# A change to a kernel

A Trainium2 kernel in Tile. Each change is traced through the code before it is run; then its result is given, and at the end why.

## The inputs

From the reference program:

~~~python
D_MODEL = 1024
BATCH = 1
SEQ = 256
DEPTH = 2
CTX_LEN = 256
GRID_W = 64
HEAD_DIM = 64
ATTN_W = D_MODEL // 2
N_HEADS = ATTN_W // HEAD_DIM
Q_PER_KV = 4
KV_HEADS = N_HEADS // Q_PER_KV
KV_W = KV_HEADS * HEAD_DIM
POOL_W = D_MODEL // 2
POOL_WINDOWS = (2, 4, 8, 16)
POOL_GROUPS = len(POOL_WINDOWS)
POOL_GW = POOL_W // POOL_GROUPS
N_BRANCH = 3
BRANCH_W = 512
WINDOW = 128
BLOCK = 128
D_FF = 128 * ((8 * D_MODEL // 3 + 127) // 128)
ROPE_THETA = 10000.0
EPS = 1e-6
NEG = -1e30
SM_SCALE = HEAD_DIM ** -0.5
IN_SPLITS = (POOL_W, ATTN_W, KV_W, KV_W, ATTN_W, KV_W, KV_W)
IN_W = sum(IN_SPLITS)
kernel_name = "hybrid_pool_window_global_gqa_dit"
_drawn_inputs = setup_inputs
def setup_inputs(seed: int = 0) -> dict:
    key = jax.random.key(seed)
    ks = jax.random.split(key, 24)
    f32 = jnp.float32
    nrm = lambda k, shp, s: jax.random.normal(k, shp, f32) * s
    D = D_MODEL
    return {
        "x": nrm(ks[0], (BATCH, SEQ, D), 1.0),
        "c": nrm(ks[1], (BATCH, D), 1.0),
        "ctx": nrm(ks[2], (BATCH, CTX_LEN, D), 1.0),
        "c_ctx": nrm(ks[3], (D,), 1.0),
        "w_mod": nrm(ks[4], (DEPTH, D, 6 * D), 0.5 * D ** -0.5),
        "b_mod": nrm(ks[5], (DEPTH, 6 * D), 0.02),
        "norm1_g": 1.0 + nrm(ks[6], (DEPTH, D), 0.02),
        "norm2_g": 1.0 + nrm(ks[7], (DEPTH, D), 0.02),
        "w_in": nrm(ks[8], (DEPTH, D, IN_W), D ** -0.5),
        "w_pool_grp": nrm(ks[9], (DEPTH, POOL_GROUPS, POOL_GW, POOL_GW), POOL_GW ** -0.5),
        "pool_scale": 1.0 + nrm(ks[10], (DEPTH, POOL_W), 0.02),
        "win_sink": nrm(ks[11], (DEPTH, N_HEADS), 0.5),
        "q_norm_g": 1.0 + nrm(ks[12], (DEPTH, HEAD_DIM), 0.02),
        "k_norm_g": 1.0 + nrm(ks[13], (DEPTH, HEAD_DIM), 0.02),
        "w_branch": nrm(ks[14], (DEPTH, N_BRANCH, BRANCH_W, D), BRANCH_W ** -0.5),
        "w_gate": nrm(ks[15], (DEPTH, N_BRANCH, D, D), D ** -0.5),
        "b_gate": nrm(ks[16], (DEPTH, N_BRANCH, D), 0.02),
        "w_out": nrm(ks[17], (DEPTH, D, D), D ** -0.5),
        "w_ff_gate": nrm(ks[18], (DEPTH, D, D_FF), D ** -0.5),
        "w_ff_val": nrm(ks[19], (DEPTH, D, D_FF), D ** -0.5),
        "conv_w": nrm(ks[20], (DEPTH, 3, D_FF), 3 ** -0.5),
        "conv_b": nrm(ks[21], (DEPTH, D_FF), 0.02),
        "w_ff_down": nrm(ks[22], (DEPTH, D_FF, D), D_FF ** -0.5),
        "final_g": 1.0 + nrm(ks[23], (D,), 0.02),
    }
def setup_inputs(seed=0):
    import zlib
    import numpy as np
    out = dict(_drawn_inputs(seed))
    spreads = {}
    factors = {'ctx': 2.704,
     'norm1_g': 8.0,
     'norm2_g': 6.483,
     'pool_scale': 8.0,
     'win_sink': 8.0,
     'q_norm_g': 8.0,
     'k_norm_g': 8.0,
     'b_gate': 8.0,
     'conv_b': 8.0,
     'final_g': 2.891}
    for name, (base, spread) in spreads.items():
        noise = np.random.default_rng([zlib.crc32(name.encode()), seed]).standard_normal(out[name].shape)
        drawn = base * np.exp(spread * noise) if base else spread * noise
        out[name] = __import__('jax').numpy.asarray(drawn.astype(out[name].dtype))
    for name, factor in factors.items():
        out[name] = (out[name] * factor).astype(out[name].dtype)
    return out
~~~

## The kernel

This version passes the check below. Parts that the changes do not touch are left out, as marked.

~~~python
from collections import deque
from contextlib import ExitStack
import concourse.bass as bass
import concourse.tile as tile
from concourse import mybir
from concourse.masks import make_identity
from concourse._compat import with_exitstack
F32 = mybir.dt.float32
F32R = mybir.dt.float32r
BF16 = mybir.dt.bfloat16
I32 = mybir.dt.int32
AF = mybir.ActivationFunctionType
ALU = mybir.AluOpType
AX = mybir.AxisListType
P = 128
D = 1024
KT = D // P
L = 256
HD = 64
NH = 8
DFF = 2816
FT = DFF // P
EPS = 1e-6
LAG = 12
SIDE, MORE, RAWS = 3.5, 5, 4
NF = ((1.8, 1.8), (2.6, 2.4))
# ... lines 27 to 34 stand in the diff
EARLY = 6
AT = (2, 9, 8, 1, 8, 22, 25)
@with_exitstack
def kernel_body(
    ctx: ExitStack,
    tc: tile.TileContext,
    x, c, ctx_in, c_ctx, w_mod, b_mod, norm1_g, norm2_g, w_in, w_pool_grp, pool_scale,
    win_sink, q_norm_g, k_norm_g, w_branch, w_gate, b_gate, w_out,
    w_ff_gate, w_ff_val, conv_w, conv_b, w_ff_down, final_g,
    cos_t, sin_t, tri_t, edge_t,
    out,
):
    nc = tc.nc
    act, dve, pe, pool_e = nc.scalar, nc.vector, nc.tensor, nc.gpsimd
    PS = bass.MemoryType.PSUM
    cst = ctx.enter_context(tc.tile_pool(name="cst", bufs=1))
    big = ctx.enter_context(tc.tile_pool(name="big", bufs=1))
    wp = ctx.enter_context(tc.tile_pool(name="wp", bufs=3))
# ... lines 53 to 59 left out
    def tmp(shape=(P, 512), name="tmp"):
        return tp.tile(list(shape), F32, tag="tmp", name=name)
# ... lines 62 to 67 left out
    def psT(shape=(P, 512), name="t"):
        return ps_t.tile(list(shape), F32, tag="t", name=name)
    def small(n, name="sm", bufs=1):
        return sp.tile([P, n], F32, tag=name, name=name, bufs=bufs)
    recent = deque(maxlen=LAG)
    def gate(ins, lag=LAG):
        if recent:
            tc.add_manual_dep(ins.ins, recent[max(0, len(recent) - lag)].ins.name,
                              mybir.DependencyInfo(mybir.DependencyClass.Sync, mybir.DependencyReason.DATA),
                              reason="paced by the products")
    ident = cst.tile([P, P], F32, name="ident")
    make_identity(nc, ident)
    identb = cst.tile([P, P], BF16, name="identb")
    dve.tensor_copy(identb, ident)
    ones = cst.tile([P, 1], F32, name="ones")
    dve.memset(ones, 1.0)
    cosT = cst.tile([P, 2, HD], F32, name="cosT")
    sinT = cst.tile([P, 2, HD], F32, name="sinT")
    edgeT = cst.tile([P, 4, 2, 8], F32, name="edgeT")
    sinkP = cst.tile([P, 2, NH], F32, name="sinkP")
    nsink = cst.tile([P, 2, NH], F32, name="nsink")
    triB = cst.tile([P, 2, P], BF16, name="triB")
    hH = [big.tile([P, 512], F32R, name=f"hH{k}") for k in range(KT)]
    hL = [big.tile([P, 512], F32R, name=f"hL{k}") for k in range(KT)]
    X = {}
    def new_x():
        t = big.tile([P, KT, 512], F32, tag="xs", name="xs")
        X["t"] = t
        X["k"] = [t[:, k] for k in range(KT)]
    st = ExitStack()
    sp0 = st.enter_context(tc.tile_pool(name="st", bufs=1))
    def rows_load(parts, name, eng):
        rows = sp0.tile([P, P], F32, name=f"rows_{name}")
        r0 = 0
        for ap in parts:
            n = ap.shape[0]
            gate(eng.dma_start(out=rows[r0:r0 + n, :], in_=ap))
            r0 += n
        return rows, r0, name
    def rows_turn(rows, r0, name):
        pt = psT((P, P), name=f"pt_{name}")
        pe.transpose(pt[:, :r0], rows[:r0, :], ident[:r0, :r0])
        t = cst.tile([P, r0], F32, name=f"cols_{name}")
        dve.tensor_copy(t, pt[:, :r0])
        return t
    def v128(ap):
        return ap.rearrange("(r p) -> r p", p=P)
    def load_a(l):
        return rows_load([v128(b_mod[l]), v128(norm1_g[l]), v128(norm2_g[l]),
                          b_gate[l].rearrange("i (r p) -> (i r) p", p=P), v128(pool_scale[l])], f"a{l}", pool_e)
    def load_b(l):
        return rows_load([conv_w[l].rearrange("i (r p) -> (i r) p", p=P), v128(conv_b[l])], f"b{l}", pool_e)
    crow = rows_load([v128(c[0]), v128(c_ctx)], "c", nc.sync)
    xn = []
    def load_x():
        for tt in range(4):
            src = x[0] if tt < 2 else ctx_in[0]
            t = sp0.tile([P, D], F32, name=f"xn{tt}")
            nc.sync.dma_start(out=t, in_=src[(tt % 2) * P:(tt % 2 + 1) * P, :])
            xn.append(t)
# ... lines 128 to 133 stand in the diff
                          reason="kept behind it on its engine")
    class Unit:
        def __init__(self, load, kt, cols, first=False):
# ... lines 137 to 142 stand in the diff
            else:
                self.raw = wp.tile([P, self.kt, self.cols], F32, tag="raw", name="raw", bufs=RAWS)
            self.load(self.raw)
            self.loaded = True
        def split(self):
            if self.first:
                self.H = sp0.tile([P, self.kt, self.cols], F32R, tag="wH0", name="wH0", bufs=4)
                self.L = sp0.tile([P, self.kt, self.cols], F32R, tag="wL0", name="wL0", bufs=4)
            else:
# ... lines 152 to 163 stand in the diff
    def split(H, Lo, src):
        act.activation(out=H, in_=src, func=AF.Copy)
# ... lines 166 to 173 stand in the diff
    def extend(steps):
        prog.extend(steps)
    def run_program():
        units, loads, seen = [], [], set()
        cur = 0
        for need, _ in prog:
            for u in need:
                u.uses += 1
# ... lines 182 to 188 stand in the diff
                        loads.append((cur, u))
        loads = [u for _, u in sorted(loads, key=lambda e: e[0])]
        nu, nl = len(units), len(loads)
        load_x()
        di = si = cur = 0
        live = [0, 0]
        def load_to(u):
            nonlocal di
            while not u.loaded:
                loads[di].dma()
                di += 1
        def split_to(n):
            nonlocal si
            while si < min(nu, n) and live[units[si].first] < 3 + units[si].first:
                load_to(units[si])
                units[si].split()
                live[units[si].first] += 1
                si += 1
        started = False
        for need, fn in prog:
            for u in need:
                if u.side:
# ... lines 211 to 217 stand in the diff
            if si < nu:
                load_to(units[min(nu - 1, si + MORE)])
            for u in need:
                u.uses -= 1
                if u.uses == 0:
                    u.H = u.L = u.raw = None
# ... lines 224 to 229 stand in the diff
    cs = cst.tile([P, 2, KT], F32, name="cs")
    csf = cs.rearrange("p s k -> p (s k)")
    dve.scalar_tensor_tensor(out=csf, in0=ct, scalar=1.0, in1=ccol, op0=ALU.add, op1=ALU.mult)
    dve.tensor_scalar(csf, csf, 0.5, None, op0=ALU.mult)
    csv = cs.rearrange("p s k -> p k s")
# ... lines 235 to 309 stand in the diff
            self.banks, self.pend = False, []
        def step(self):
            if self.pos < len(self.ops):
                prog.append(self.ops[self.pos])
                self.pos += 1
        def require(self, l, i):
            while self.pos < self.end[l, i]:
                self.step()
            prog.append(((), self.flush))
        def flush(self):
            fins, self.pend = self.pend, []
            for f in fins:
                f()
        def whole(self):
            while 0 < self.pos < len(self.ops) and self.open[self.pos - 1]:
                self.step()
        def switch(self, on):
            def fn():
                self.banks = on
            prog.append(((), fn))
        def op(self, need, fn, open_):
            self.ops.append((need, fn))
            self.open.append(open_)
        def mod(self, l, i):
            ns_ = 2 if l == 0 or i < 2 else 1
            for hf in range(2):
                S = {}
                for k in range(KT):
                    if k % 2 == 0:
                        c0 = i * D + hf * 512
                        u = unit(w_mod[l, k * P:(k + 2) * P, c0:c0 + 512], 2, 512)
                        u.side = True
                    self.op((u,), self.acc(S, ns_, k, u, [self.fin(S, l, i, hf, s) for s in range(ns_)]), k < KT - 1)
# ... lines 343 to 346 left out
        def acc(self, S, ns_, k, u, fins):
            def rows():
                return [md.tile([P, 512], F32, tag=f"ma{s}", name="ma") for s in range(ns_)]
            def fn():
                raw = u.raw[:, k % 2]
                if k == 0:
                    if not self.banks:
                        self.flush()
                    S["in"] = self.banks
                    S["a"] = [psS(name="mb") for _ in range(ns_)] if self.banks else rows()
                for s in range(ns_):
                    if k == 0:
                        dve.tensor_scalar(S["a"][s], raw, cs[:, s, k:k + 1], None, op0=ALU.mult)
                    else:
                        dve.scalar_tensor_tensor(out=S["a"][s], in0=raw, scalar=cs[:, s, k:k + 1], in1=S["a"][s],
                                                 op0=ALU.mult, op1=ALU.add)
                if k == KT - 1:
                    if S["in"]:
                        banks, S["a"] = S["a"], rows()
                        for s in range(ns_):
                            act.activation(out=S["a"][s], in_=banks[s], func=AF.Copy)
                    self.pend = fins
            return fn
        def fin(self, S, l, i, hf, s):
            def fn():
                pt = psT((P, 4, P), name="mpt")
                for m in range(4):
                    pe.transpose(pt[:, m], S["a"][s][:, m * P:(m + 1) * P], ident)
                red = small(4, "mred", 2)
                dve.tensor_reduce(out=red, in_=pt, axis=AX.X, op=ALU.add)
                o = modv[l][i][:, hf * 4:hf * 4 + 4, s]
                b = colsA[l][:, i * 8 + hf * 4:i * 8 + hf * 4 + 4]
                if i in (1, 4):
                    g0 = (48 if i == 1 else 56) + hf * 4
                    dve.tensor_tensor(out=red, in0=red, in1=b, op=ALU.add)
                    dve.scalar_tensor_tensor(out=o, in0=red, scalar=1.0, in1=colsA[l][:, g0:g0 + 4],
                                             op0=ALU.add, op1=ALU.mult)
                elif i in (2, 5):
                    dve.tensor_tensor(out=red, in0=red, in1=b, op=ALU.add)
                    dve.tensor_scalar(o, red, 0.5, None, op0=ALU.mult)
                else:
                    dve.tensor_tensor(out=o, in0=red, in1=b, op=ALU.add)
            return fn
    bg = Background()
    def apply_h(k, sl, s, G, S, rB):
        u = tmp((P, sl.stop - sl.start), name="hu")
        dve.scalar_tensor_tensor(out=u, in0=X["k"][k][:, sl], scalar=G[:, k, s:s + 1], in1=rB,
                                 op0=ALU.mult, op1=ALU.mult)
        act.activation(out=hH[k][:, sl], in_=u, func=AF.Identity, bias=S[:, k, s:s + 1])
        lastop["apply"] = dve.scalar_tensor_tensor(out=hL[k][:, sl], in0=u, scalar=S[:, k, s:s + 1],
                                                   in1=hH[k].bitcast(F32)[:, sl], op0=ALU.add, op1=ALU.subtract)
    SS = {}
    def sumsq(k, sl, ps=None):
        if k == 0:
            if sl.start == 0:
                SS.clear()
                SS["t"] = cst.tile([P, 512], F32, tag="ss", name="ss")
            act.activation(out=SS["t"][:, sl], in_=X["k"][k][:, sl], func=AF.Square)
            return
        sq = tmp((P, sl.stop - sl.start), name="sq") if k >= KT - 2 else ps[:, sl]
        act.activation(out=sq, in_=X["k"][k][:, sl], func=AF.Square)
        if k < KT - 2:
            dve.tensor_tensor(out=SS["t"][:, sl], in0=SS["t"][:, sl], in1=sq, op=ALU.add)
        else:
            SS.setdefault(sl.start, []).append(sq)
    def norm_sums(sl):
        N = {}
        nt = (sl.stop - sl.start) // P
        def a():
            pv = psT((P, nt), name="pv")
            sums = [SS["t"][:, sl]] + SS[sl.start]
            for i, sq in enumerate(sums):
                for t in range(nt):
                    pe.matmul(pv[:, t:t + 1], lhsT=sq[:, t * P:(t + 1) * P], rhs=ones,
                              start=(t == 0 and i == 0), stop=(t == nt - 1 and i == len(sums) - 1))
            N["r"] = spread_a(pv, nt)
        return ((), a), N
    def norm_parts(sl, s, G, S):
        a, N = norm_sums(sl)
        def b():
            N["rB"] = spread_b(N["r"], (sl.stop - sl.start) // P)
        def tile(k):
            return ((), lambda: apply_h(k, sl, s, G, S, N["rB"]))
        return [a, ((), b)] + [tile(k) for k in range(KT)]
    closing, keep = set(), []
    def gemm_pair(wsrc, rows, j, rH, rL, sls, done, share=False):
        steps = []
        ps = [None, None]
        nk = rows // P
        us = None
        for si, sl in enumerate(sls):
            if us is None or not share:
                us = []
                k0 = 0
                while k0 < nk:
                    n = min(4, nk - k0)
                    us.append((k0, n, unit(wsrc[k0 * P:(k0 + n) * P, j * 256:(j + 1) * 256], n, 256)))
                    if len(sls) > 1 and not share:
                        us[-1][2].lay = 3
                    k0 += n
            for k0, n, w in us:
                for k in range(n):
                    for m in range(2):
                        def fn(w=w, k=k, g=k0 + k, m=m, sl=sl, si=si):
                            if g == 0 and si == 0:
                                ps[m] = psA(name="gp")
                            ml = slice(m * P, (m + 1) * P)
                            mm3(ps[m][:, sl], w.H[:, k, ml], w.L[:, k, ml], rH(g)[:, sl], rL(g)[:, sl],
                                g == 0, g == nk - 1)
                            if g == nk - 1:
                                done(m, si, ps[m])
                        steps.append(((w,), fn))
        closing.add(id(steps[-1]))
        keep.append(steps)
        return steps
    def gemm_tile(wsrc, rows, c, rH, rL, sl, done):
        steps, S = [], {}
        nk = rows // P
        for k0 in range(0, nk, 8):
            n = min(8, nk - k0)
            w = unit(wsrc[k0 * P:(k0 + n) * P, c * P:(c + 1) * P], n, P)
            for k in range(n):
                def fn(w=w, k=k, g=k0 + k):
                    if g == 0:
                        S["ps"] = psA(name="gp")
                    mm3(S["ps"][:, sl], w.H[:, k], w.L[:, k], rH(g)[:, sl], rL(g)[:, sl], g == 0, g == nk - 1)
                    if g == nk - 1:
                        done(S["ps"])
                steps.append(((w,), fn))
        return steps
    class Proj:
        def __init__(self, l, c0, qtiles):
            self.l, self.c0, self.qt = l, c0, qtiles
# ... lines 480 to 485 stand in the diff
                def fn(t=t):
                    if f and t == 0:
                        self.q = {}
                        kv = [psS((P, 2, 256), name="pkv") for _ in range(2)]
                        self.kv = {t: kv[t // 2][:, t % 2] for t in range(4)}
                    if f and t in self.qt:
                        self.q[t] = psA(name="pq")
                    sl = slice(t * P, (t + 1) * P)
                    if t in self.qt:
                        mm3(self.q[t], hH[g][:, sl], hL[g][:, sl], w.H[:, 0, :512], w.L[:, 0, :512], f, e)
                    mm3(self.kv[t], hH[g][:, sl], hL[g][:, sl], w.H[:, 0, 512:], w.L[:, 0, 512:],
                        f and t % 2 == 0, e and t % 2 == 1)
                out.append(((w,), fn))
            return out
    def start_x():
        new_x()
        ssum = small(4, "xss")
        for tt in range(4):
            for j in range(2):
                pt = psA((P, 4, P), name="ptx")
                for i in range(4):
                    k = j * 4 + i
                    pe.transpose(pt[:, i], xn[tt][:, k * P:(k + 1) * P], ident)
                lastop["x"] = dve.tensor_copy(X["t"][:, j * 4:j * 4 + 4, tt * P:(tt + 1) * P], pt)
# ... lines 510 to 547 stand in the diff
        triT = sp0.tile([P, 2, P], F32, name="triT")
        for o, i_ in ((cosT, cos_t.rearrange("(b p) d -> p b d", p=P)),
                      (sinT, sin_t.rearrange("(b p) d -> p b d", p=P)),
                      (triT, tri_t.rearrange("b p d -> p b d")),
                      (edgeT, edge_t.partition_broadcast(P)), (sinkP, win_sink.partition_broadcast(P))):
            gate(pool_e.dma_start(out=o, in_=i_))
        late["rows"], late["tri"] = rows, triT
    def late_turn():
        colsB[0], colsA[1], colsB[1] = [rows_turn(*r) for r in late["rows"]]
        after(dve.tensor_copy(triB, late["tri"]), lastop["apply"])
        after(dve.tensor_scalar(nsink, sinkP, -1.0, None, op0=ALU.mult), lastop["apply"])
        for l in range(2):
            t = cst.tile([P, 24], F32, name=f"bgh{l}")
# ... lines 561 to 567 stand in the diff
    for i in range(6):
        bg.mod(1, i)
    def layer(l):
        now[0] = l
        T = 512 if l == 0 else 256
        qtiles = list(range(4)) if l == 0 else [0, 1]
        ns = T // 256
        full = [slice(0, T)]
        streams = [(slice(s * 256, (s + 1) * 256), s) for s in range(ns)]
        pools = {}
# ... lines 578 to 580 left out
        def open_mix():
            pools["mix"] = mix.enter_context(tc.tile_pool(name=f"mix{l}", bufs=1, reuse_waits="tile"))
            pools["att"] = att.enter_context(tc.tile_pool(name=f"att{l}", bufs=1, reuse_waits="tile"))
            for nm, gsrc in (("q", q_norm_g), ("k", k_norm_g)):
                gB = cst.tile([P, HD], F32, tag=f"gB{nm}", name=f"gB{nm}")
                pool_e.dma_start(out=gB, in_=gsrc[l].partition_broadcast(P))
                if nm == "q":
                    pool_e.tensor_scalar(gB, gB, 0.125, None, op0=ALU.mult)
                cg = cst.tile([P, 2, HD], F32, tag=f"cg{nm}", name=f"cg{nm}")
                sg = cst.tile([P, 2, HD], F32, tag=f"sg{nm}", name=f"sg{nm}")
                g5 = gB.rearrange("p (a h e) -> p a h e", a=2, h=2)
                for b in range(2):
                    pool_e.tensor_tensor(out=cg[:, b], in0=cosT[:, b], in1=gB, op=ALU.mult)
                    s5 = sg[:, b].rearrange("p (a h e) -> p a h e", a=2, h=2)
                    t5 = sinT[:, b].rearrange("p (a h e) -> p a h e", a=2, h=2)
                    for h in range(2):
                        pool_e.tensor_tensor(out=s5[:, :, h], in0=t5[:, :, h], in1=g5[:, :, 1 - h], op=ALU.mult)
                tabs[nm] = (gB, cg, sg)
        def atile(shape, dt, tag, bufs=1):
            return pools["att"].tile(list(shape), dt, tag=tag, name=tag, bufs=bufs)
        class Y:
            def __init__(self):
                self.t = None
            def get(self):
                if self.t is None:
# ... lines 606 to 608 left out
        def bc(t, n):
            return t.unsqueeze(1).to_broadcast([P, n, HD])
        def rope(src, n, ctab, stab, dst, t2):
# ... lines 612 to 615 left out
            for h in range(2):
                dve.tensor_tensor(out=t5[:, :, :, h], in0=s5[:, :, :, 1 - h],
                                  in1=st5[:, :, h].unsqueeze(1).to_broadcast([P, n, 2, 16]), op=ALU.mult)
            dve.tensor_tensor(out=dst, in0=dst, in1=t2, op=ALU.add)
        class Heads:
            def __init__(self, proj, glob):
                self.proj, self.glob = proj, glob
                self.raw, self.qT, self.kn, self.n = {}, {}, {}, 0
            def alloc(self):
                self.kT = atile([P, 4, 512], F32R, "kT")
                self.V = atile([P, 4, 2, 2, HD], F32R, "V")
                if l == 0:
                    self.qx = big.tile([P, KT, 512], F32, tag="xs", name="qx").rearrange("p k t -> p (k t)")
                else:
                    self.qx = atile([P, KT * 512], F32, "qx")
                self.tmp = [self.qx[:, 2560 + 512 * i:3072 + 512 * i] for i in range(3)]
                if self.glob:
                    self.ms = small(40, "ms", 2)
                    dve.memset(self.ms, 1.0)
            def evac_q(self, t):
                r = self.raw.setdefault(t, self.qx[:, t * 640:(t + 1) * 640])
                act.activation(out=r[:, 0:512], in_=self.proj.q[t], func=AF.Copy)
            def evac_kv(self, t):
                r = self.raw.setdefault(t, self.qx[:, t * 640:(t + 1) * 640])
                act.activation(out=r[:, 512:640], in_=self.proj.kv[t][:, 0:128], func=AF.Copy)
                split(self.V[:, t, :, 0], self.V[:, t, :, 1],
                      self.proj.kv[t][:, 128:256].rearrange("p (n d) -> p n d", d=HD))
            def stats(self, t):
                a0 = 0 if t in qtiles else 512
                n = (640 - a0) // HD
                sq = self.qx[:, 2560:2560 + n * HD].rearrange("p (n d) -> p n d", d=HD)
                r3 = self.raw[t][:, a0:640].rearrange("p (n d) -> p n d", d=HD)
                act.activation(out=sq, in_=r3, func=AF.Square)
                dve.tensor_reduce(out=self.ms[:, t * 10 + 10 - n:t * 10 + 10], in_=sq, axis=AX.X, op=ALU.add)
            def rstats(self):
                dve.tensor_scalar(self.ms, self.ms, 1.0 / HD, EPS, op0=ALU.mult, op1=ALU.add)
                self.r = rsqrt(self.ms, 40, "hr")
            def prep(self, t, kind):
# ... lines 654 to 657 left out
                u = self.tmp[self.n % 2][:, :n * HD].rearrange("p (n d) -> p n d", d=HD)
                self.n += 1
                t2 = self.tmp[2][:, :n * HD].rearrange("p (n d) -> p n d", d=HD)
                if self.glob:
                    gB, cg, sg = tabs[kind]
                    o = t * 10 + (0 if kind == "q" else 8)
                    r = self.r[:, o:o + n].unsqueeze(2).to_broadcast([P, n, HD])
# ... lines 665 to 674 left out
            def k_dve(self, t):
                u = self.prep(t, "k")
                kn = tmp((P, 2, 2, 2, HD), name="kn")
                kr = kn.bitcast(F32R)
                for e in range(2):
                    act.activation(out=kr[:, :, 0, e], in_=u, func=AF.Copy)
                for e in range(2):
                    dve.tensor_tensor(out=kr[:, :, 1, e], in0=u, in1=kn[:, :, 0, e], op=ALU.subtract)
                self.kn[t] = kn
            def k_pe(self, t):
                kn = self.kn.pop(t)
                pt = psT((P, 4, P), name="ptk")
                for i in range(4):
                    pe.transpose(pt[:, i], kn[:, i // 2, i % 2].rearrange("p a d -> p (a d)"), ident)
                act.activation(out=self.kT[:, :, t * P:(t + 1) * P], in_=pt, func=AF.Copy)
# ... lines 690 to 692 left out
            def q_dve(self, t, g):
                qn = tmp((P, 4, 2, HD), name="qn")
                uu = self.u[:, g * 4:(g + 1) * 4]
                act.activation(out=qn.bitcast(F32R)[:, :, 0], in_=uu, func=AF.Copy)
                dve.tensor_tensor(out=qn.bitcast(F32R)[:, :, 1], in0=uu, in1=qn[:, :, 0], op=ALU.subtract)
                self.qn = qn
            def q_pe(self, t, g):
                pt = psT((P, 4, P), name="ptq")
                for h in range(4):
                    pe.transpose(pt[:, h], self.qn[:, h].rearrange("p a d -> p (a d)"), ident)
                act.activation(out=self.qT[t][:, g * 4:(g + 1) * 4], in_=pt, func=AF.Copy)
# ... lines 704 to 716 left out
        class Att:
            def __init__(self, hd, y):
                self.hd, self.y, self.window = hd, y, not hd.glob
                self.units = [(t, kv, par, j) for t in qtiles for kv in range(2) for par in range(2) for j in range(2)]
                self.st = {}
# ... lines 722 to 724 left out
            def scores(self, i):
# ... lines 726 to 729 left out
                S = psS((P, nkey), name="S")
# ... lines 731 to 762 left out
            def turn(self, i):
                t, kv, par, j = self.units[i]
                lat, nkt, koff = self.dims(t)
                pr = self.st.pop(i)[0]
                if j == 0:
                    self.st["p", i // 2] = [atile([P, 4, 2, P], F32R, f"p{x}", 2) for x in "HL"]
                pH, pL = self.st["p", i // 2]
                pt = psT((P, nkt, P), name="ptp")
                for k in range(nkt):
                    pe.transpose(pt[:, k], pr[:, k * P:(k + 1) * P], ident)
                split(pH[:, :nkt, j], pL[:, :nkt, j], pt)
            def values(self, q):
                t, kv, par, _ = self.units[2 * q]
# ... lines 776 to 778 left out
                O = self.O
                for i, p in enumerate(self.st.pop(("p", q))):
                    for k in range(nkt):
                        kk = k + (0 if lat else 2)
                        mm = pe.matmul(O[:, par], lhsT=self.hd.V[:, kk, kv].rearrange("p v d -> p (v d)"),
# ... lines 784 to 813 left out
        def pool_branch(y):
            W = 272
            steps = []
            S = {}
# ... lines 818 to 824 left out
            def pooled(g):
# ... lines 826 to 828 left out
                cur = 1
                dve.tensor_tensor(out=pl[:, 1, :, 1:W], in0=pp[:, :, 0:W - 1], in1=pp[:, :, 1:W], op=ALU.add)
                lo, hi, sh = 1, W, 1
                for _ in range(g):
                    a, b = pl[:, cur], pl[:, 3 - cur]
                    lo, hi = lo + sh, hi - sh
                    dve.tensor_tensor(out=b[:, :, lo:hi], in0=a[:, :, lo - sh:hi - sh],
                                      in1=a[:, :, lo + sh:hi + sh], op=ALU.add)
                    cur, sh = 3 - cur, sh * 2
# ... lines 838 to 843 left out
                pds = [tp.tile([P, ns, 256], F32R, tag="tmp", name="pd") for _ in range(2)]
# ... lines 845 to 857 left out
            for j in range(2):
                pair = gemm_pair(w_in[l, :, 0:512], D, j, lambda k: hH[k], lambda k: hL[k], full,
# ... lines 860 to 869 left out
        def gate_branch(i, y, mrg=None):
            steps = []
            for j in range(4):
                gt = {}
                def gdone(m, s, ps, gt=gt, j=j):
                    gt[m] = gtt()
                    act.activation(out=gt[m][:, :T], in_=ps[:, :T], func=AF.Tanh, scale=0.5,
                                   bias=bgh[l][:, i * 8 + 2 * j + m:i * 8 + 2 * j + m + 1])
# ... lines 878 to 943 left out
        def after_proj(hd):
            def fn():
                hd.alloc()
                for t in range(4):
                    if t in qtiles:
                        hd.evac_q(t)
                    hd.evac_kv(t)
# ... lines 951 to 1025 left out
        last = out_gemm(w_out[l], D, lambda k: mrg[0][k], lambda k: mrg[1][k], modv[l][2], 4)
# ... lines 1027 to 1044 left out
        for j in range(FT // 2):
            av = {}
            def gdone(m, si, ps, av=av, j=j):
# ... lines 1048 to 1054 left out
                act.activation(out=a, in_=g3, func=AF.Identity, scale=cB[:, FT + f:FT + f + 1],
                               bias=cB[:, 3 * FT + f:3 * FT + f + 1])
# ... lines 1057 to 1078 left out
        if l == 0:
            last = out_gemm(w_ff_down[l], DFF, rh, rl, modv[l][5], 6)
# ... lines 1081 to 1086 left out
        else:
# ... lines 1088 to 1094 left out
            def turn(k):
                def fn():
                    pt = psT((P, 2, P), name="ptn")
                    for t in range(2):
                        pe.transpose(pt[:, t], X["k"][k][:, t * P:(t + 1) * P], ident)
                    for t in range(2):
                        ks = slice(k * P, (k + 1) * P)
                        dve.tensor_tensor(out=F["x"][t][:, ks], in0=pt[:, t], in1=F["g"][:, ks], op=ALU.mult)
                return ((), fn)
# ... lines 1104 to 1138 left out
def _shape_tables():
    import numpy as np
    half = HD // 2
    row = np.repeat(np.arange(L // 64), 64).astype(np.float32)
    col = np.tile(np.arange(64), L // 64).astype(np.float32)
# ... lines 1144 to 1180 left out
~~~

## The check

Each version is built for the chip and then run in the instruction-level simulator with its race detector on. The run must end, and the outputs must be finite and agree with the reference within bounds. A version can fail by a data race, a semaphore race, a deadlock, NaN or inf, wrong values, a read of memory that it has not written, or a refusal by the build. The simulator fills memory that was never written with NaN and refuses most reads of bytes that still belong to an earlier tile. Tile gives a tile its slot at its first write; tiles of one tag take their slots in the order in which the code first writes them, while other ready work may be reordered; a deadlock over slots is found when the kernel is built.

## Change 1, to the kernel above

~~~diff
--- before.py
+++ after.py
@@ -27,8 +27,7 @@
 FIRST = ((2, 3), (3, 7))
 SHARE = ((0.25, 0.5, 0.25, 0.25, 0.33, 0.25, 0.25), (0.05, 0.05, 0.03, 0.05, 0, 0.03, 0))
 BETW = 0
-ORD = 6
-FPOOL = (5, 7, 8)
+WARM = 9
 ANORMS = (1,)
 PGAP = 4
 ONPOOL = ((0, 1, 2, 3), (0, 1, 2), (), (1, 2))
@@ -128,6 +127,13 @@
     arow0 = load_a(0)
     now = [2]
     lastop = {}
+    fixed = [True]
+    def pin(eng, ins):
+        if fixed[0]:
+            if eng in lastop:
+                after(ins, lastop[eng])
+            lastop[eng] = ins
+        return ins
     def after(ins, prev):
         tc.add_manual_dep(ins.ins, prev.ins.name,
                           mybir.DependencyInfo(mybir.DependencyClass.NoSync, mybir.DependencyReason.SCHED_ONLY),
@@ -137,6 +143,7 @@
             self.load, self.kt, self.cols, self.first, self.loaded = load, kt, cols, first, False
             self.lay = now[0]
             self.uses, self.idx, self.H, self.L, self.side = 0, None, None, None, False
+            self.key = None
         def dma(self):
             if self.first:
                 self.raw = sp0.tile([P, self.kt, self.cols], F32, tag="raw0", name="raw0", bufs=6)
@@ -152,12 +159,14 @@
                 self.H = wp.tile([P, self.kt, self.cols], F32R, tag="wH", name="wH")
                 self.L = wp.tile([P, self.kt, self.cols], F32R, tag="wL", name="wL")
             h = act.activation(out=self.H, in_=self.raw, func=AF.Copy)
-            eng = pool_e if (self.idx % 4) in ONPOOL[self.lay] or self.idx in FPOOL else dve
+            eng = pool_e if self.idx is not None and (self.idx % 4) in ONPOOL[self.lay] else dve
             lo = eng.tensor_tensor(out=self.L, in0=self.raw, in1=self.H.bitcast(F32), op=ALU.subtract)
-            if self.idx < ORD:
-                after(h, lastop["sq"])
-                if eng is dve:
-                    after(lo, lastop["magic"])
+            if self.idx is None:
+                pin("act", h)
+                pin("dve", lo)
+            elif self.idx < 3:
+                after(h, lastop["act"])
+                after(lo, lastop["dve"])
             self.raw = None
     def unit(src, kt, cols):
         return Unit(lambda raw: nc.sync.dma_start(out=raw, in_=src.rearrange("(k p) f -> p k f", p=P)), kt, cols)
@@ -166,8 +175,10 @@
         dve.tensor_tensor(out=Lo, in0=src, in1=H.bitcast(F32), op=ALU.subtract)
     def mm3(o, aH, aL, bH, bL, first, last):
         recent.append(pe.matmul(o, lhsT=aH, rhs=bH, start=first, stop=False))
+        if "mods" in lastop:
+            after(recent[-1], lastop.pop("mods"))
         pe.matmul(o, lhsT=aH, rhs=bL, start=False, stop=False)
-        pe.matmul(o, lhsT=aL, rhs=bH, start=False, stop=last)
+        lastop["pe"] = pe.matmul(o, lhsT=aL, rhs=bH, start=False, stop=last)
     prog = []
     def add(fn, need=()):
         prog.append((tuple(need), fn))
@@ -182,7 +193,7 @@
                 if id(u) not in seen:
                     seen.add(id(u))
                     if u.side:
-                        loads.append((cur + SIDE, u))
+                        loads.append((cur + SIDE if u.key is None else u.key, u))
                     else:
                         cur = u.idx = len(units)
                         units.append(u)
@@ -211,7 +222,7 @@
                     load_to(u)
                 else:
                     cur = max(cur, u.idx)
-            if started or need:
+            if started or any(not u.side for u in need):
                 split_to(cur + 1 + AHEAD)
                 started = True
             fn()
@@ -224,6 +235,10 @@
                     if not u.side:
                         live[u.first] -= 1
     AHEAD = 2
+    zero = sp0.tile([P, 512], BF16, name="zero")
+    dve.memset(zero, 0.0)
+    for _ in range(WARM):
+        pe.matmul(psT(name="warm"), lhsT=zero[:, :P], rhs=zero, start=True, stop=True)
     ccol = rows_turn(*crow)
     ct = small(16, "ct")
     tanh_c = act.activation(out=ct, in_=ccol, func=AF.Tanh, scale=0.5)
@@ -235,75 +250,92 @@
     cHL = cst.tile([P, KT, 2, 2], F32R, name="cHL")
     dve.tensor_copy(cHL[:, :, :, 0], csv)
     dve.tensor_tensor(out=cHL[:, :, :, 1], in0=csv, in1=cHL.bitcast(F32)[:, :, :, 0], op=ALU.subtract)
-    def rsqrt(v, n, name="rs", apart=False):
+    def rsqrt(v, n, name="rs"):
         r = small(n, f"{name}_r", 2)
-        lastop["magic"] = dve.tensor_scalar(r.bitcast(I32), v.bitcast(I32), -0.5, float(0x5F3759DF), op0=ALU.mult, op1=ALU.add)
+        dve.tensor_scalar(r.bitcast(I32), v.bitcast(I32), -0.5, float(0x5F3759DF), op0=ALU.mult, op1=ALU.add)
         t = small(n, f"{name}_t", 2)
         for _ in range(3):
-            if apart:
-                pool_e.tensor_tensor(out=t, in0=r, in1=r, op=ALU.mult)
-                pool_e.tensor_tensor(out=t, in0=t, in1=v, op=ALU.mult)
-                pool_e.tensor_scalar(t, t, -0.5, 1.5, op0=ALU.mult, op1=ALU.add)
-                pool_e.tensor_tensor(out=r, in0=r, in1=t, op=ALU.mult)
-            else:
-                dve.tensor_tensor(out=t, in0=r, in1=r, op=ALU.mult)
-                dve.scalar_tensor_tensor(out=t, in0=t, scalar=-0.5, in1=v, op0=ALU.mult, op1=ALU.mult)
-                dve.scalar_tensor_tensor(out=r, in0=t, scalar=1.5, in1=r, op0=ALU.add, op1=ALU.mult)
+            dve.tensor_tensor(out=t, in0=r, in1=r, op=ALU.mult)
+            dve.scalar_tensor_tensor(out=t, in0=t, scalar=-0.5, in1=v, op0=ALU.mult, op1=ALU.mult)
+            last = dve.scalar_tensor_tensor(out=r, in0=t, scalar=1.5, in1=r, op0=ALU.add, op1=ALU.mult)
+        if fixed[0]:
+            lastop["dve"] = last
         return r
-    def spread_a(ssum, n=2, apart=False):
+    def spread_a(ssum, n=2):
         v = small(n, "nv", 2)
         dve.tensor_scalar(v, ssum, 1.0 / D, EPS, op0=ALU.mult, op1=ALU.add)
-        return rsqrt(v, n, "rs", apart)
+        return rsqrt(v, n, "rs")
     def spread_b(r, n):
         pb = psT((P, n * P), name="rBp")
         for t in range(n):
-            pe.matmul(pb[:, t * P:(t + 1) * P], lhsT=r[:, t:t + 1].to_broadcast([P, P]), rhs=ident,
-                      start=True, stop=True)
+            lastop["pe"] = pe.matmul(pb[:, t * P:(t + 1) * P], lhsT=r[:, t:t + 1].to_broadcast([P, P]),
+                                     rhs=ident, start=True, stop=True)
         return pb
     modv = [[cst.tile([P, 8, 2], F32, name=f"mod{l}_{i}") for i in range(6)] for l in range(2)]
     colsA = [None, None]
     colsB = [None, None]
-    def first_mod(j):
-        S = {}
-        us = []
-        def mk(u):
+    class FirstMod:
+        def __init__(self, j):
+            self.j = j
+            self.us = [self.unit(u) for u in range(2)]
+        def unit(self, u):
             def load(raw):
                 r4 = raw.rearrange("p k (i f) -> p k i f", i=2)
                 for i in range(2):
-                    c0 = i * D + j * P
+                    c0 = i * D + self.j * P
                     nc.sync.dma_start(out=r4[:, :, i], in_=w_mod[0, u * 512:(u + 1) * 512, c0:c0 + P]
                                       .rearrange("(k p) f -> p k f", p=P))
-            return Unit(load, 4, 256, True)
-        def step(u, w):
+            w = Unit(load, 4, 256, True)
+            w.side, w.key = True, self.j - 0.5
+            return w
+        def split(self, u):
+            add(self.us[u].split, [self.us[u]])
+        def products(self, u):
+            w = self.us[u]
             def fn():
                 if u == 0:
-                    S["pm"] = psT((4, 256), name="pm")
-                pm = S["pm"]
+                    self.pm = psT((4, 256), name="pm")
                 for k in range(4):
                     kk = u * 4 + k
                     cw = cHL[:, kk].rearrange("p s h -> p (s h)")
-                    pe.matmul(pm, lhsT=cw, rhs=w.H[:, k, :], start=(kk == 0), stop=False)
-                    pe.matmul(pm, lhsT=cw, rhs=w.L[:, k, :], start=False, stop=(kk == 7))
+                    mm = pe.matmul(self.pm, lhsT=cw, rhs=w.H[:, k, :], start=(kk == 0), stop=False)
+                    if k == 0:
+                        after(mm, lastop["pe"])
+                    mm = pe.matmul(self.pm, lhsT=cw, rhs=w.L[:, k, :], start=False, stop=(kk == 7))
+                lastop["pe"] = lastop["mods"] = mm
                 if u == 1:
-                    S["row"] = tmp((4, 256), name="mrow")
-                    act.activation(out=S["row"], in_=pm, func=AF.Copy)
-            return fn
-        for u in range(2):
-            us.append(mk(u))
-            add(step(u, us[u]), [us[u]])
-        def fin():
-            pt = psT((P, 2, 4), name="mt")
+                    self.row = tmp((4, 256), name="mrow")
+                    pin("act", act.activation(out=self.row, in_=self.pm, func=AF.Copy))
+            add(fn, [w])
+        def turn(self):
+            pt = self.pt = psT((P, 2, 2), name="mt")
             for i in range(2):
-                pe.transpose(pt[:, i], S["row"][:, i * P:(i + 1) * P], ident[:4, :4])
-            mt = small(8, "mt", 2).rearrange("p (i s h) -> p i s h", i=2, s=2)
-            dve.tensor_copy(mt.rearrange("p i s h -> p i (s h)"), pt)
-            for i, col in ((0, 0), (1, 8)):
-                dve.scalar_tensor_tensor(out=modv[0][i][:, j], in0=mt[:, i, :, 0],
-                                         scalar=colsA[0][:, col + j:col + j + 1],
-                                         in1=mt[:, i, :, 1], op0=ALU.add, op1=ALU.add)
-            dve.tensor_scalar(modv[0][1][:, j], modv[0][1][:, j], 1.0, colsA[0][:, 48 + j:49 + j],
-                              op0=ALU.add, op1=ALU.mult)
-        return fin
+                mm = pe.matmul(pt[:, i], lhsT=self.row[:, i * P:(i + 1) * P], rhs=late["pair"],
+                               start=(i == 0), stop=(i == 1))
+                if i == 0:
+                    after(mm, lastop["pe"])
+            lastop["pe"] = lastop["mods"] = mm
+        def apply(self):
+            j = self.j
+            pin("dve", dve.tensor_scalar(modv[0][0][:, j], self.pt[:, 0], colsA[0][:, j:j + 1], None, op0=ALU.add))
+            pin("dve", dve.tensor_scalar(modv[0][1][:, j], self.pt[:, 1], late["b1"][:, j:j + 1],
+                                         colsA[0][:, 48 + j:49 + j], op0=ALU.add, op1=ALU.mult))
+            self.u = [tmp((P, 256), name="hu") for _ in range(2)]
+            for s in range(2):
+                pin("dve", dve.scalar_tensor_tensor(out=self.u[s], in0=X["k"][j][:, s * 256:(s + 1) * 256],
+                                                    scalar=modv[0][1][:, j, s:s + 1], in1=rBs[s],
+                                                    op0=ALU.mult, op1=ALU.mult))
+        def parts(self):
+            j = self.j
+            for s in range(2):
+                sl = slice(s * 256, (s + 1) * 256)
+                pin("act", act.activation(out=hH[j][:, sl], in_=self.u[s], func=AF.Identity,
+                                          bias=modv[0][0][:, j, s:s + 1]))
+            for s in range(2):
+                sl = slice(s * 256, (s + 1) * 256)
+                lastop["apply"] = pin("dve", dve.scalar_tensor_tensor(
+                    out=hL[j][:, sl], in0=self.u[s], scalar=modv[0][0][:, j, s:s + 1],
+                    in1=hH[j].bitcast(F32)[:, sl], op0=ALU.add, op1=ALU.subtract))
     class Background:
         def __init__(self):
             self.ops, self.pos, self.end, self.open = [], 0, {}, []
@@ -480,6 +512,9 @@
         def steps(self, g):
             w = Unit(lambda raw: nc.sync.dma_start(
                 out=raw[:, 0], in_=w_in[self.l, g * P:(g + 1) * P, self.c0:self.c0 + 768]), 1, 768)
+            if self.c0 == 512 and self.l == 0:
+                w.side, w.key = True, g
+            self.w = w
             out = []
             f, e = g == 0, g == KT - 1
             for t in range(4):
@@ -510,38 +545,65 @@
             sq = sp0.tile([P, D], F32, tag="xsq", name="xsq", bufs=2)
             lastop["sq"] = act.activation(out=sq, in_=xn[tt], func=AF.Square, accum_out=ssum[:, tt:tt + 1])
             after(lastop["sq"], tanh_c)
-        r = spread_a(ssum, 4, True)
+        lastop["act"] = lastop["sq"]
+        colsA[0] = rows_turn(*arow0)
+        late["b1"] = cst.tile([P, KT], F32, name="b1")
+        dve.tensor_scalar(late["b1"], colsA[0][:, KT:2 * KT], 1.0, None, op0=ALU.add)
+        i4 = ident[:4, :4].rearrange("p (s h) -> p s h", s=2)
+        late["pair"] = cst.tile([4, 2], F32, name="pair")
+        dve.tensor_tensor(out=late["pair"], in0=i4[:, :, 0], in1=i4[:, :, 1], op=ALU.add)
+        late["r"] = spread_a(ssum, 4)
+    def start_spread():
+        pb = spread_b(late["r"], 4)
         for s in range(2):
-            pb = spread_b(r[:, 2 * s:2 * s + 2], 2)
             rB = sp0.tile([P, 256], F32, name=f"rB{s}")
-            act.activation(out=rB, in_=pb, func=AF.Copy)
+            pin("act", act.activation(out=rB, in_=pb[:, s * 256:(s + 1) * 256], func=AF.Copy))
             rBs.append(rB)
-        colsA[0] = rows_turn(*arow0)
     rBs = []
-    SPILL = 2
+    SPILL = 5
     xsp = dp.tile([P, KT, 512], F32, name="xsp")
     proj_w = Proj(0, 512, range(4))
-    def start_apply(j):
-        def fn():
-            for s in range(2):
-                apply_h(j, slice(s * 256, (s + 1) * 256), s, modv[0][1], modv[0][0], rBs[s])
-        return fn
+    late = {}
     add(start_x)
-    fins = {0: first_mod(0)}
-    add(fins[0])
-    add(start_apply(0))
-    fins[1] = first_mod(1)
+    fm = [FirstMod(j) for j in range(KT)]
+    pj = []
     for j in range(KT):
+        steps = proj_w.steps(j)
+        pj.append((proj_w.w, steps))
+    def split_w(j):
+        add(pj[j][0].split, [pj[j][0]])
+    fm[0].split(0)
+    fm[0].split(1)
+    add(start_spread)
+    fm[0].products(0)
+    fm[0].products(1)
+    split_w(0)
+    fm[1].split(0)
+    add(fm[0].turn)
+    for j in range(KT):
+        add(fm[j].apply)
+        if j + 1 < KT:
+            fm[j + 1].split(1)
+        add(fm[j].parts)
         if j + 2 < KT:
-            fins[j + 2] = first_mod(j + 2)
+            fm[j + 2].split(0)
         if j + 1 < KT:
-            add(fins[j + 1])
-            add(start_apply(j + 1))
-        extend(proj_w.steps(j))
+            split_w(j + 1)
+        steps = pj[j][1]
+        extend(steps[:1])
+        if j + 1 < KT:
+            fm[j + 1].products(0)
+            fm[j + 1].products(1)
+            extend(steps[1:2])
+            add(fm[j + 1].turn)
+            extend(steps[2:])
+        else:
+            extend(steps[1:])
         if j == 0:
             add(lambda: late_setup())
         if j == SPILL:
             add(lambda: nc.sync.dma_start(out=xsp, in_=X["t"]))
+    add(lambda: fixed.__setitem__(0, False))
     bgh = []
     def late_setup():
         rows = [load_b(0), load_a(1), load_b(1)]
@@ -561,7 +623,6 @@
             dve.tensor_scalar(t, colsA[l][:, 64:88], 0.5, None, op0=ALU.mult)
             bgh.append(t)
         st.close()
-    late = {}
     add(late_turn)
     for i in range(2, 6):
         bg.mod(0, i)
~~~

### Trace

1. The diff in order.
 - Constants: `ORD` and `FPOOL` go; `WARM = 9` arrives.
 - `fixed` and `pin`: scheduling-only edges chained through `lastop["act"]` and `lastop["dve"]`.
 - `Unit`: a new `key`. `split` pins when `idx is None`, and holds units with `idx < 3` behind the last pinned operations.
 - `mm3`: an edge on `lastop["mods"]`, and `lastop["pe"]` is set.
 - `run_program`: a side unit's load position becomes `u.key` when set; splitting ahead starts only at a step that needs a unit that is not a side unit.
 - Warm-up: nine products into psT tiles from a zeroed BF16 tile `zero`.
 - `rsqrt`/`spread_a`/`spread_b`: the Pool variant goes, and one spread covers four columns in one PSUM tile.
 - `FirstMod`: side units keyed `j - 0.5`; tags raw0, wH0, wL0, tmp and psT; a 4-row product with `late["pair"]`.
 - `Proj.steps`: for layer 0 and `c0 == 512`, side units keyed `g`; tags raw, wH and wL.
 - `start_x`, `start_spread` and the program list: new order, `SPILL = 5`, explicit `split_w`.

2. Warm-up. `dve.memset(zero, 0.0)` writes the whole [128, 512] tile before any product reads it. Each output is 512 fp32 values, or 2048 bytes, one bank. Nothing reads these tiles, and both operands are BF16. The suspicion of an unwritten read closes at the memset.

3. Is the pair product right? `cw` holds rows (s, h), so `pm` has four rows: s0h0, s0h1, s1h0, s1h1. `pair` adds the two h columns of the 4×4 identity, giving [[1,0],[1,0],[0,1],[0,1]]. So `pt[:, i, s]` is the sum of both halves. The two products share one bank, with `start` true only for i = 0. The Trainium skill's PSUM page says that the first one clears the bits of the bank, and a later product without the flag overwrites where the bit is clear. Product 1 addresses other columns, so it overwrites. The values hold.

4. Biases. `late["b1"]` is `colsA[0][:, 8:16] + 1`, so `apply` gives (product + bias + 1) × norm1_g, and the shift takes column `j`. The old formulas gave the same. `colsA[0]`, `b1` and `pair` are written in `start_x`, the first program step. `rBs` is filled in `start_spread`, before `fm[0].apply`. Names hold.

5. First reads of `lastop`. `"act"` is set at the end of the square loop, and `"dve"` by `rsqrt` while `fixed[0]` is true, both in `start_x`. `"pe"` is set by `spread_b` before `fm[0].products(0)`. `"mods"` is popped only when present. No missing key arises on these paths.

6. tmp and psT slots. Code order is row0, hu0a, hu0b, row1, hu1a and so on. Row0 is last read by `turn`, before hu0a is written; both hu tiles end in `parts`, before row1. In psT, the order is rBp, pm0, mt0, pm1, mt1. With even two slots, mt0 follows the copies to `rB`, and pm1 follows the copy to row0. Each release precedes its reuse in code order, so nothing crosses here.

7. Load order. A side unit appends `(cur + SIDE if u.key is None else u.key, u)`. A unit that is not a side unit sets `cur = u.idx = len(units)` and appends `(cur, u)`. Before the change the first products and the projection counted in `units`, so later units had larger positions. Now both are side units, so the first `gemm` unit of layer 0, n0, gets `idx` 0. Keys are then FM0 −0.5 (twice); p0 0 and n0 0; FM1 0.5 (twice); p1 1 and n1 1; FM2 1.5 (twice); p2 2 and n2 2; and onwards. `sorted` is stable and p0 was seen first. Here p_g is projection unit g, and n_i is unit i of layer 0.

8. When are they traced? After `fn()` of every step, `if si < nu: load_to(units[min(nu - 1, si + MORE)])` runs whether or not `started` is set. On step one `si` is 0 and MORE is 5, so every load up to n5 is traced. Does that matter, given that n units are split much later?

9. Count slots of tag raw, `bufs=RAWS`, RAWS = 4. Neither p nor n has `first`, so both use this tag. First-write order is p0, n0, p1, n1, p2, n2, p3, n3, p4 and so on.
 - p0, n0, p1, n1 fill four slots.
 - p0's split frees one: p2 enters. p1's split frees one: n2 enters. Held: n0, n1, n2, p2.
 - p2's split frees one: p3 enters. p3's split frees one: n3 enters. Held: n0, n1, n2, n3.
 - p4 now needs one of the n tiles to be released.
 Background units with no key (3.5 or more) share this tag and can only take slots as well.

10. Can n0 be split early, as ready work that is reordered? `split_to` runs only with `started` or at a step needing a non-side unit. The program up to `fixed.__setitem__` needs only FirstMod and p units, so n0's split is traced after p7's. That split writes a tile of tag wH, and so do p4 to p7 through `split_w`. Tiles of one tag are first written in code order, so n0's H comes after p4's H. p4's H reads p4's raw tile, whose load waits for an n tile's release. Also, `after(h, lastop["act"])` for `idx < 3` puts n0's activation behind the last pinned activation, which comes from `fm[7].parts` or later.

11. The cycle: p4's load waits for a raw slot held by n0 to n3; their release needs n0's split at the least; n0's split waits behind p4's split by wH order; p4's split waits for p4's load. No buffer count from left-out lines enters, because RAWS, the tags and the sort are all printed. wH's three buffers do not alter first-write order. Four non-side units are there to hold the slots: `pool_branch` alone makes two pairs of two units each from `gemm_pair(w_in...)` with D = 1024 rows. The cycle holds on every schedule.

12. Remaining place: the low part of an `idx < 3` unit may run on Pool while its edge names a Vector instruction. It is a scheduling-only edge to an earlier instruction; by itself it closes no loop. The Trainium skill does not say how the builder treats it.

13. Weighing: arithmetic, PSUM bits and new names close. The raw-tag cycle is certain and is met while slots are assigned, before any value exists. The forecast is a deadlock over slots, found by the build.

Verdict before the run: it deadlocks (chance of passing: 5 in 100).

### Result

The version deadlocked.

~~~text
DeadlockException: Deadlock detected!
Tile gBq_8477 (needed by I-8478, InstDMACopy from kernel.py::647) is waiting for a slot of tag 'gBq' (without tag= or offset=, a tile's tag is its name) of pool 'cst' (bufs=1); all of that tag's slots are held by gBq_941.
Tile gBk_8488 (needed by I-8489, InstDMACopy from kernel.py::647) is waiting for a slot of tag 'gBk' (without tag= or offset=, a tile's tag is its name) of pool 'cst' (bufs=1); all of that tag's slots are held by gBk_952.
Tile raw_306 (needed by I-307, InstDMACopy from kernel.py::513) is waiting for a slot of tag 'raw' (without tag= or offset=, a tile's tag is its name) of pool 'wp' (bufs=4); all of that tag's slots are held by raw_268, raw_278, raw_288, raw_298.
If the tiles on a line above must be live at the same time, raise bufs= for their tag or give some of them another tag.
  line 1237, in kernel: with _tile.TileContext(nc) as tc:
~~~

## Trying a fix

Steps 7 to 11 found it. The waiting raw_306, at line 513, is p4; raw_268, raw_278, raw_288 and raw_298 are n0 to n3, ten apart as step 7's order gives. The gBq and gBk waits follow. Keyed loads must sort before every non-keyed load.

~~~diff
--- before.py
+++ after.py
@@ -194,5 +194,5 @@
                     seen.add(id(u))
                     if u.side:
-                        loads.append((cur + SIDE if u.key is None else u.key, u))
+                        loads.append((cur + SIDE if u.key is None else u.key - KT, u))
                     else:
                         cur = u.idx = len(units)
~~~

Keyed loads now sort at -8.5 to -1, before n0 at 0 and before every background load. Tag raw therefore receives p0 to p7 first, in the order of their splits, and n0 to n3 take slots only as those splits free them. No buffer is added. The remaining risks are a fault the deadlock hid, such as values or races in the new start, and the scheduling edge from a Pool instruction to a Vector one. They look smaller than the cure. Chance of passing: 77 in 100.

The patched version passed the check.

The run confirms that sorting the keyed loads first ends the deadlock, and shows no second fault under the check; the patched version was not run on a chip. The patch cures the fault. It gives up the early places of the ordinary loads (n0 to n6) among the keyed loads. The cause's "must sort before every non-keyed load" is too strong: FirstMod loads write tag `raw0`, and only the projection loads share `raw` with the ordinary ones. Even there, up to three loads that are split only after p7 could stand ahead of a projection load, because the fourth slot would still pass the projection loads through; the fourth such load closes the cycle.

## Why change 1 failed

The rule is Tile's slot order: tiles of one tag are first written in code order, so loads into a shared tag have to be traced in an order that the later splits can release. Before the change the projection units counted in `units`, so their loads sorted ahead of layer 0's ordinary loads and were split ahead of them too. `w.side, w.key = True, g` removed that protection. The `gBq` and `gBk` lines are likely later work stuck behind the same stall.

On a chip. The build stops while the instructions are being ordered, so no program exists and nothing reaches a chip.

The trace in hindsight. Steps 7 to 11 decided it, and they hold. Step 8 also holds: `si` 0 plus MORE 5 gives n5, so every load sorted up to n5 is traced at the first step. Step 6 rested on an assumption about psT slots ("even two"), whose count is left out. Step 12's doubt about Pool edges is settled by the run: the patched version keeps those lines and passes. No second fault was named.

To carry over. When a change gives some loads explicit sort keys and takes them out of the unit count, list the merged load order of each shared tag against its slot count and the order of the steps that release its slots.
